# A change to a kernel

A Trainium2 kernel in raw Bass. Each change is traced through the code before it is run; then its result is given, and at the end why.

## The inputs

From the reference program:

~~~python
D_MODEL = 1024
BATCH = 1
SEQ = 1024
DEPTH = 1
DEC_BATCH = 1
DEC_SEQ = 2048
PAST_LEN = 128
N_META = 16
GRID_W = 64
Q_BLOCK = 128
ROPE_THETA = 10000.0
NORM_EPS = 1e-6
GQA_HEADS = 8
GQA_KV_HEADS = 2
GQA_HEAD_DIM = 64
GQA_WIDTH = GQA_HEADS * GQA_HEAD_DIM
MLA_HEADS = 8
MLA_Q_RANK = 256
MLA_KV_RANK = 128
MLA_NOPE_DIM = 64
MLA_ROPE_DIM = 32
MLA_V_DIM = 64
MLA_QK_DIM = MLA_NOPE_DIM + MLA_ROPE_DIM
MLA_WIDTH = MLA_HEADS * MLA_V_DIM
D_MIX = GQA_WIDTH + MLA_WIDTH
IN_SPLITS = (GQA_HEADS * GQA_HEAD_DIM,
             GQA_KV_HEADS * GQA_HEAD_DIM,
             GQA_KV_HEADS * GQA_HEAD_DIM,
             MLA_Q_RANK,
             MLA_KV_RANK,
             MLA_ROPE_DIM)
D_IN = 512 + 128 + 128 + 256 + 128 + 32
IN_SPLIT_POINTS = (512, 640, 768, 1024, 1152)
N_GROUPS = 4
EXPERTS_PER_GROUP = 8
N_EXPERTS = N_GROUPS * EXPERTS_PER_GROUP
TOP_K = 2
D_EXPERT = 256
MOE_BLOCK = 128
kernel_name = "hymba_gqa_mla_hier_moe_encoder"
~~~

The reference program's inputs, by name, type and shape:

~~~text
x_prompt: float32 [1, 1024, 1024]
x_sample: float32 [1, 2048, 1024]
meta_tokens: float32 [16, 1024]
norm_mix_g: float32 [1, 1024]
w_in: float32 [1, 1024, 1184]
gqa_q_norm_g: float32 [1, 64]
gqa_k_norm_g: float32 [1, 64]
mla_q_norm_g: float32 [1, 256]
mla_kv_norm_g: float32 [1, 128]
w_mla_q_up: float32 [1, 256, 768]
w_mla_kv_up: float32 [1, 128, 1024]
gqa_out_norm_g: float32 [1, 512]
mla_out_norm_g: float32 [1, 512]
w_out: float32 [1, 1024, 1024]
norm_ffn_g: float32 [1, 1024]
w_router_group: float32 [1, 1024, 4]
b_router_group: float32 [1, 4]
w_router_expert: float32 [1, 1024, 32]
b_router_expert: float32 [1, 32]
w_expert_gate: float32 [1, 32, 1024, 256]
w_expert_up: float32 [1, 32, 1024, 256]
w_expert_down: float32 [1, 32, 256, 1024]
norm_final_g: float32 [1024]
~~~

## The kernel

This version passes the check below. Parts that the changes do not touch are left out, as marked.

~~~python
import numpy as np
import concourse.bass as bass
from concourse import mybir
from contextlib import ExitStack
F32 = mybir.dt.float32
F32R = mybir.dt.float32r
I32 = mybir.dt.int32
U32 = mybir.dt.uint32
ALU = mybir.AluOpType
ACT = mybir.ActivationFunctionType
AX = mybir.AxisListType
P = 128
D = 1024
KC = D // P
# ... lines 15 to 17 left out
TILES = TOK // P
# ... lines 19 to 21 left out
GH, GKV, GD = 8, 2, 64
# ... lines 23 to 25 left out
ZG = 3
ZW = 396
D_PAD = ZG * ZW
# ... lines 29 to 34 left out
G, EPG, E = 4, 8, 32
# ... lines 36 to 39 left out
def stage_project(nc, t):
    BT = 2
    BW = BT * P
    ROUNDS = TILES // (2 * BT)
    TR = 1056
    with ExitStack() as ctx:
# ... lines 46 to 76 left out
        hsn = sb("hsn", [P, 12])
        hstd = sb("hstd", [P, 12])
        hr = sb("hr", [P, 12])
        tA = sb("tA", [P, 4, GD])
        qn = sb("qn", [P, 640])
        qs = sb("qs", [P, 640])
        kr_tmp = sb("kr_tmp", [P, 2 * RD])
        kr_hi = sb("kr_hi", [RD + 1, 2, BW], F32R)
        kr_lo = sb("kr_lo", [RD, 2, BW], F32R)
        cqT = sb("cqT", [P, 2, BW])
        ckvT = sb("ckvT", [P, BW])
        vst_g = sb("vst_g", [P, 2, BT, PAIRS, VC])
        vst_m = sb("vst_m", [P, BT, MH, VC])
        SIZES = [("qk_hi", 2 * 5 * BW), ("qk_lo", 2 * 5 * BW), ("mk_hi", 4 * BW), ("mk_lo", 4 * BW),
                 ("qn_hi", 4 * BW), ("qn_lo", 4 * BW), ("qr_hi", 2 * BW), ("qr_lo", 2 * BW), ("trin", 2 * TR)]
        stage = sb("stage", [P, sum(n for _, n in SIZES)])
        assert KC * D_PAD <= sum(n for _, n in SIZES)
        at = {}
        off = 0
        for name, n in SIZES:
            at[name] = stage[:, off:off + n]
            off += n
        qk_hi, qk_lo = [at[n].rearrange("p (b a n) -> p b a n", b=2, a=5) for n in ("qk_hi", "qk_lo")]
        mk_hi, mk_lo, qn_hi, qn_lo = [at[n].rearrange("p (a n) -> p a n", a=4) for n in ("mk_hi", "mk_lo", "qn_hi", "qn_lo")]
        qr_hi, qr_lo = [at[n].rearrange("p (a n) -> p a n", a=2) for n in ("qr_hi", "qr_lo")]
        trin = at["trin"].rearrange("p (s n) -> p s n", s=2)
        w_raw = stage[:, 0:KC * D_PAD].rearrange("p (c n) -> p c n", c=KC)
        psX = ps("psX", [P, 2, 512])
        psZ = ps("psZ", [P, ZG, 512])
        psR = ps("psR", [P, 3 * 512])
        setup = sem("setup")
        w_loaded = [sem(f"w_loaded{c}") for c in range(KC // 2)]
        up_loaded = sem("up_loaded")
        ones_stored = sem("ones_stored")
        consts = sem("consts")
        w_rounded, w_rest = sem("w_rounded"), sem("w_rest")
        x_loaded, xt_loaded = sem("x_loaded"), sem("xt_loaded")
        tab_loaded = [sem("tab_loaded0"), sem("tab_loaded1")]
        col_loaded = sem("col_loaded")
        std_ready, rstd_ready = sem("std_ready"), sem("rstd_ready")
        xt_rounded, xt_rest = sem("xt_rounded"), sem("xt_rest")
        z_psum, z_ready, sq_ready = sem("z_psum"), sem("z_ready"), sem("sq_ready")
        hs_ready, hstd_ready = sem("hs_ready"), sem("hstd_ready")
        rope_ready = sem("rope_ready")
        v_copied = sem("v_copied")
        tr_psum, tr_hi, tr_done = sem("tr_psum"), sem("tr_hi"), sem("tr_done")
        mla_psum, mla_a, mla_d, mla_rope = sem("mla_psum"), sem("mla_a"), sem("mla_d"), sem("mla_rope")
        stored_t = [sem("stored_t0"), sem("stored_t1")]
        stored_m = sem("stored_m")
        carrier, pool_carrier = sem("carrier"), sem("pool_carrier")
        FULL = [("v", 0), ("v", 1), ("k", 0), ("k", 1), ("n", 0), ("n", 1), ("r", 0), ("s", 0)]
        FIRST = [("v", 1), ("k", 0), ("k", 1)]
        BY_ACT, BY_DVE = "vkn", "knrs"
        def count(units, kinds):
            return sum(kind in kinds for kind, _ in units)
        def past(B, kinds):
# ... lines 133 to 138 stand in the diff
        block = ctx.enter_context(nc.Block())
        def place(k):
            return [(1, 1), (0, 0), (0, 1), (1, 0)][k]
        def tile_use(g, k):
            return 2 * g + (1 + k) // 2, (1 + k) % 2
        def rounds(engine, body):
            body(0, True, False)
            with engine.Fori(1, ROUNDS - 1) as g:
                body(g, False, False)
            body(ROUNDS - 1, False, True)
        def batch_of(g, k, first):
            if k == 1:
                return None if first else 2 * g - 1
            return 2 * g
        @block.sync
        def _(sp):
            def load_x(T):
                sp.dma_start(x[:, :], t["xall"][bass.ds(T * P, P), :]).then_inc(x_loaded, 16)
            def load_xt(T):
                sp.dma_start(x_raw[:, :, :], t["xallT"][bass.ds(T * P, P), :].rearrange("p (c n) -> p c n", c=KC)).then_inc(xt_loaded, 16)
            def load_tab(T, s):
                sp.dma_start(tab[:, s, :], t["rope_rows"][bass.ds(T * P, P), :]).then_inc(tab_loaded[s], 16)
            def load_cols(B):
                sp.dma_start(colc[:, :, :], t["rope_cols"].rearrange("k p n -> p k n")[:, :, bass.ds(B * BW, BW)]).then_inc(col_loaded, 16)
            def store_t(B, b):
                meta = B is None
                c = slice(P, P + META) if meta else slice(0, BW)
                n = META if meta else BW
                kc = bass.ds(0, META) if meta else bass.ds(B * BW + META, BW)
                out = []
                for kv in range(GKV):
                    r = slice(GD * kv, GD * kv + GD)
                    p = slice(2 * kv * GD, 2 * kv * GD + 2 * GD)
                    out += [(t["KGH"][p, kc].rearrange("(d r) n -> r d n", d=2),
                             qk_hi[r, b, 4, c].unsqueeze(1).broadcast_to([GD, 2, n])),
                            (t["KGL"][2 * kv:2 * kv + 2, 0:GD, kc].rearrange("d r n -> r d n"),
                             qk_lo[r, b, 4, c].unsqueeze(1).broadcast_to([GD, 2, n]))]
                out += [(t["KRH"][:, kc], kr_hi[:, b, c].bitcast(F32)), (t["KRL"][:, kc], kr_lo[:, b, c].bitcast(F32))]
                g = slice(0, PAIRS * VC)
                if meta:
                    out += [(t["V"][kc, g], vst_g[0:META, b, 1, :, :].rearrange("p h c -> p (h c)"))]
                else:
                    qc = bass.ds(B * BW, BW)
                    out += [(t["QGH"].rearrange("(j p) n -> p j n", p=P)[:, :, qc], qk_hi[:, b, 0:4, :]),
                            (t["QGL"].rearrange("(j p) n -> p j n", p=P)[:, :, qc], qk_lo[:, b, 0:4, :]),
                            (t["V"][kc, g].rearrange("(j p) c -> p j c", p=P),
                             vst_g[:, b, :, :, :].rearrange("p j h c -> p j (h c)"))]
                assert len(out) == (META_T if meta else STORES_T)
                for o, i in out:
                    sp.dma_start(o, i).then_inc(stored_t[b], 16)
            def store_m(B):
                meta = B is None
                c = slice(P, P + META) if meta else slice(0, BW)
                kc = bass.ds(0, META) if meta else bass.ds(B * BW + META, BW)
                out = [(t[name].rearrange("(j p) n -> p j n", p=P)[:, :, kc], tile[:, :, c])
                       for name, tile in (("KMH", mk_hi), ("KML", mk_lo))]
                g = slice(PAIRS * VC, NV * VC)
# ... lines 196 to 206 left out
            def batch_t(U, B, b):
                sp.wait_ge(tr_done, U + 1)
                sp.sem_inc(carrier, 1)
                sp.wait_ge(v_copied, U + 1)
                sp.sem_inc(carrier, 1)
                store_t(B, b)
            def batch_m(B):
                sp.wait_ge(mla_a, past(B, BY_ACT) + count(FIRST if B is None else FULL, BY_ACT))
                sp.sem_inc(carrier, 1)
                if B is None:
                    sp.wait_ge(mla_d, count(FIRST, BY_DVE))
# ... lines 218 to 252 left out
            def body(g, first, last):
                for k in range(4):
                    T = 4 * g + 1 + k
                    _, s = tile_use(g, k)
                    if k % 2 == 0:
                        batch_t(T - 1, None if first and k == 0 else (2 * g - 1 if k == 0 else 2 * g), place(k)[0])
                    if not (last and k >= 2):
                        sp.wait_ge(rope_ready, T + 1)
                        sp.sem_inc(carrier, 1)
                        load_tab(T + 2, s)
                    if not (last and k >= 1):
                        next_x(T + 3)
                    if k % 2 == 1:
                        B = batch_of(g, k, first)
                        batch_m(B)
                        if B is not None:
                            load_cols(B + 1)
            rounds(sp, body)
            batch_t(LAST, 2 * ROUNDS - 1, 1)
            batch_m(2 * ROUNDS - 1)
            sp.wait_ge(ones_stored, 16)
            sp.wait_ge(stored_t[0], 16 + 16 * STORES_T * ROUNDS)
            sp.wait_ge(stored_t[1], 16 * (META_T + STORES_T * ROUNDS))
            sp.wait_ge(stored_m, 16 * (META_M + STORES_M * 2 * ROUNDS))
        def wait_stored_t(engine, g, b):
            engine.wait_ge(stored_t[b], (16 if b == 0 else 16 * META_T) + 16 * STORES_T * g)
        def wait_stored_m(engine, B):
            if B is not None:
                engine.wait_ge(stored_m, 16 * META_M + 16 * STORES_M * B)
        @block.gpsimd
        def _(pool):
            def v_copy(T, s, b, j):
                pool.wait_ge(z_ready, 3 * T + 2)
                pool.sem_inc(pool_carrier, 1)
                for copy in range(2):
                    i = nc.gpsimd.tensor_copy(vst_g[:, b, j, copy:PAIRS:2, 0:VD],
                                              z[:, s, ZV:ZCQ].rearrange("p (h c) -> p h c", c=VD))
                i.then_inc(v_copied, 1)
            pool.sem_inc(stored_t[0], 16)
            nc.gpsimd.memset(vst_g[:, :, :, :, :], 1.0)
            pool.drain()
            v_copy(0, 0, 1, 1)
            def body(g, first, last):
                for k in range(4):
                    T = 4 * g + 1 + k
                    _, s = tile_use(g, k)
                    b, j = [(0, 0), (0, 1), (1, 0), (1, 1)][k]
                    if j == 0:
                        wait_stored_t(pool, g, b)
                        pool.sem_inc(pool_carrier, 1)
                    v_copy(T, s, b, j)
            rounds(pool, body)
        @block.scalar
        def _(act):
            def xt_round(T, s):
                act.wait_ge(xt_loaded, 16 * T + 16)
                nc.scalar.activation(xT_hi[:, s, :, :], x_raw[:, :, :], ACT.Copy).then_inc(xt_rounded, 1)
            def x_stats(T, s):
                act.drain()
                act.wait_ge(x_loaded, 16 * T + 16)
                nc.scalar.activation(junk[:, :], x[:, :], ACT.Square, accum_out=ssq[:, s:s + 1])
# ... lines 314 to 325 stand in the diff
                    if b == 1:
                        act.drain()
                        if some_before or isinstance(T, int) and T == 1:
                            act.wait_ge(hs_ready, T)
                        nc.scalar.activation(sq[:, 0:2 * ZW], z[:, s, 0:2 * ZW], ACT.Square).then_inc(sq_ready, 1)
                act.drain()
                nc.scalar.activation(sq[:, 2 * ZW:ZKR], z[:, s, 2 * ZW:ZKR], ACT.Square).then_inc(sq_ready, 1)
            def head_std(T):
                act.wait_ge(hs_ready, T + 1)
                nc.scalar.activation(hstd[:, :], hsn[:, :], ACT.Sqrt, bias=eps[:, 0:1]).then_inc(hstd_ready, 1)
            def tr_out(U, b, j):
                act.wait_ge(tr_psum, U + 1)
                cols = slice(j * P, j * P + P)
# ... lines 339 to 348 stand in the diff
                    bank = psX[:, u % 2, :]
                    two = bank.rearrange("p (a n) -> p a n", a=2)
                    pair = slice(2 * j, 2 * j + 2)
                    if kind == "n":
                        nc.scalar.activation(qn_hi[:, pair, :].bitcast(F32R), two, ACT.Copy, scale=MSCALE).then_inc(mla_a, 1)
                    elif kind == "k" and B is None:
                        nc.scalar.activation(mk_hi[:, pair, P:P + META].bitcast(F32R), two[:, :, 0:META], ACT.Copy).then_inc(mla_a, 1)
                    elif kind == "k":
                        nc.scalar.activation(mk_hi[:, pair, :].bitcast(F32R), two, ACT.Copy).then_inc(mla_a, 1)
                    else:
                        r = META if B is None else P
                        nc.scalar.activation(vst_m[0:r, j, :, 0:VD],
                                             bank[0:r, :].rearrange("p (h c) -> p h c", c=VD), ACT.Copy).then_inc(mla_a, 1)
            act.wait_ge(consts, 1)
            xt_round(0, 0)
            x_stats(0, 0)
            act.wait_ge(setup, 16 * 6)
            for c in range(KC):
                act.wait_ge(w_loaded[c // 2], 16)
                nc.scalar.activation(w_hi[:, c, :], w_raw[:, c, :], ACT.Copy, scale=g_mix[:, c:c + 1]).then_inc(w_rounded, 1)
            xt_round(1, 1)
            x_stats(1, 1)
            z_out(0, 0, some_before=False)
            head_std(0)
            act.wait_ge(z_psum, 3)
            xt_round(2, 0)
            x_stats(2, 0)
            def body(g, first, last):
# ... lines 377 to 386 stand in the diff
                    tr_out(T - 1, b, j)
                    if not (last and k >= 2):
                        xt_round(T + 2, s)
# ... lines 390 to 396 stand in the diff
                dve.wait_ge(xt_rounded, T + 1)
                nc.vector.tensor_tensor(xT_lo[:, s, :, :], x_raw[:, :, :], xT_hi[:, s, :, :].bitcast(F32),
                                        ALU.subtract).then_inc(xt_rest, 1)
            def x_rstd(T, s):
                dve.wait_ge(std_ready, T + 1)
                nc.vector.reciprocal(rstd[:, s:s + 1], std[:, s:s + 1]).then_inc(rstd_ready, 1)
            def tr_out(U, b, j):
                dve.wait_ge(tr_psum, U + 1)
                dve.wait_ge(tr_hi, U + 1)
                cols = slice(j * P, j * P + P)
                nc.vector.tensor_tensor(cqT[:, :, cols], psR[:, 640:896].rearrange("p (a n) -> p a n", a=2),
                                        g_cq[:, :].unsqueeze(2).broadcast_to([P, 2, P]), ALU.mult)
                nc.vector.tensor_scalar(ckvT[:, cols], psR[:, 896:1024], g_ckv[:, 0:1], None, ALU.mult)
                nc.vector.tensor_tensor(kr_lo[:, b, cols], psR[0:RD, 1024:1152], kr_hi[0:RD, b, cols].bitcast(F32),
                                        ALU.subtract)
                nc.vector.tensor_tensor(qk_lo[:, b, :, cols].bitcast(F32R), psR[:, 0:640].rearrange("p (a n) -> p a n", a=5),
                                        qk_hi[:, b, :, cols], ALU.subtract).then_inc(tr_done, 1)
            def reduce(T, n, s):
                dve.drain()
                dve.wait_ge(sq_ready, 2 * T + 1)
                nc.vector.tensor_reduce(hss[:, 0:10], sq[:, 0:640].rearrange("p (h c) -> p h c", c=GD), AX.X, ALU.add)
                dve.wait_ge(sq_ready, 2 * T + 2)
                nc.vector.tensor_reduce(hss[:, 10:11], sq[:, ZCQ:ZCKV], AX.X, ALU.add)
                nc.vector.tensor_reduce(hss[:, 11:12], sq[:, ZCKV:ZKR], AX.X, ALU.add)
                dve.drain()
                nc.vector.tensor_tensor(hsn[:, :], hss[:, :], inv_n[:, :], ALU.mult).then_inc(hs_ready, 1)
                dve.wait_ge(tab_loaded[s], 16 * n + 16)
                for j in range(4):
                    nc.vector.scalar_tensor_tensor(tA[:, j, :], tab[:, s, (j % 2) * GD:(j % 2) * GD + GD],
                                                   GSCALE if j < 2 else 1.0, g_rows[:, j, :], ALU.mult, ALU.mult)
            def rope(T, s):
                dve.wait_ge(hstd_ready, T + 1)
                nc.vector.reciprocal(hr[:, :], hstd[:, :])
                dve.drain()
                heads = z[:, s, 0:640].rearrange("p (h c) -> p h c", c=GD)
                nc.vector.tensor_tensor(qn[:, :].rearrange("p (h c) -> p h c", c=GD), heads,
                                        hr[:, 0:10].unsqueeze(2).broadcast_to([P, 10, GD]), ALU.mult)
                nc.vector.tensor_scalar(trin[:, s, 640:896], z[:, s, ZCQ:ZCKV], hr[:, 10:11], None, ALU.mult)
                nc.vector.tensor_scalar(trin[:, s, 896:1024], z[:, s, ZCKV:ZKR], hr[:, 11:12], None, ALU.mult)
                dve.drain()
                for lo, n, j in ((0, GH, 0), (512, GKV, 2)):
                    q3 = qn[:, lo:lo + n * GD].rearrange("p (h c) -> p h c", c=GD)
                    q4 = qn[:, lo:lo + n * GD].rearrange("p (h i two) -> p h i two", h=n, two=2)
                    s4 = qs[:, lo:lo + n * GD].rearrange("p (h i two) -> p h i two", h=n, two=2)
                    tb = tA[:, j + 1, :].rearrange("p (i two) -> p i two", two=2)
                    for e in range(2):
                        nc.vector.tensor_tensor(s4[:, :, :, e], q4[:, :, :, 1 - e],
                                                tb[:, :, e].unsqueeze(1).broadcast_to([P, n, GD // 2]), ALU.mult)
                    dst = trin[:, s, lo:lo + n * GD].rearrange("p (h c) -> p h c", c=GD)
                    nc.vector.tensor_tensor(dst, q3, tA[:, j, :].unsqueeze(1).broadcast_to([P, n, GD]), ALU.mult)
                kr = z[:, s, ZKR:D_IN].rearrange("p (i two) -> p i two", two=2)
                ks = kr_tmp[:, 0:RD].rearrange("p (i two) -> p i two", two=2)
                sn = tab[:, s, 160:192].rearrange("p (i two) -> p i two", two=2)
                for e in range(2):
                    nc.vector.tensor_tensor(ks[:, :, e], kr[:, :, 1 - e], sn[:, :, e], ALU.mult)
                nc.vector.tensor_tensor(kr_tmp[:, RD:2 * RD], z[:, s, ZKR:D_IN], tab[:, s, 128:160], ALU.mult)
# ... lines 453 to 467 stand in the diff
                        dve.wait_ge(mla_a, acts)
                    two = psX[:, u % 2, :].rearrange("p (a n) -> p a n", a=2)
                    pair = slice(2 * j, 2 * j + 2)
                    if kind == "k":
                        c = slice(P, P + META) if B is None else slice(0, BW)
                        src = two[:, :, 0:META] if B is None else two
                        i = nc.vector.tensor_tensor(mk_lo[:, pair, c].bitcast(F32R), src, mk_hi[:, pair, c], ALU.subtract)
                    elif kind == "n":
                        i = nc.vector.scalar_tensor_tensor(qn_lo[:, pair, :].bitcast(F32R), two, MSCALE, qn_hi[:, pair, :],
                                                           ALU.mult, ALU.subtract)
                    elif kind == "r":
                        i = nc.vector.tensor_tensor(qr_lo[:, :, :], two, colc[:, 0, :].unsqueeze(1).broadcast_to([P, 2, BW]), ALU.mult)
                    else:
                        i = nc.vector.tensor_tensor(qr_hi[:, :, :], two, colc[:, 1, :].unsqueeze(1).broadcast_to([P, 2, BW]), ALU.mult)
                    i.then_inc(mla_d, 1)
            def mla_rope_out():
                dve.drain()
                nc.vector.tensor_tensor(qr_lo[:, :, :], qr_lo[:, :, :], qr_hi[:, :, :], ALU.add)
                dve.drain()
                nc.vector.tensor_copy(qr_hi[:, :, :].bitcast(F32R), qr_lo[:, :, :])
                dve.drain()
                nc.vector.tensor_tensor(qr_lo[:, :, :].bitcast(F32R), qr_lo[:, :, :], qr_hi[:, :, :],
                                        ALU.subtract).then_inc(mla_rope, 1)
            nc.vector.memset(eps[:, :], EPS).then_inc(consts, 1)
            nc.vector.memset(kr_hi[RD:RD + 1, :, :].bitcast(F32), 1.0)
            nc.vector.memset(vst_m[:, :, :, :], 1.0)
            dve.drain()
            xt_lo(0, 0)
            x_rstd(0, 0)
            dve.wait_ge(setup, 16 * 6)
            for c in range(KC):
                dve.wait_ge(w_rounded, c + 1)
                nc.vector.scalar_tensor_tensor(w_lo[:, c, :], w_raw[:, c, :], g_mix[:, c:c + 1], w_hi[:, c, :].bitcast(F32),
                                               ALU.mult, ALU.subtract).then_inc(w_rest, 1)
            xt_lo(1, 1)
            x_rstd(1, 1)
            reduce(0, 0, 0)
            rope(0, 0)
            xt_lo(2, 0)
            x_rstd(2, 0)
            def body(g, first, last):
                for k in range(4):
# ... lines 510 to 535 stand in the diff
                        pe.wait_ge(z_ready, 3 * T - 2 + b)
                    n = 0
                    for c in range(KC):
                        for xx, ww in ((xT_hi, w_hi), (xT_hi, w_lo), (xT_lo, w_hi)):
# ... lines 540 to 546 stand in the diff
                    pe.wait_ge(tr_done, U)
                for j in range(9):
# ... lines 549 to 566 stand in the diff
                    if kind == "v":
                        r = META if B is None else P
                        i = nc.tensor.matmul(bank[0:r, :], ckvT[:, j * P:j * P + r], w_vup[:, :], start=True, stop=True)
                    else:
                        c = slice(P, P + META) if B is None else slice(0, BW)
                        n = META if B is None else BW
                        for e in range(2):
                            if kind == "k":
                                q = 2 * j + e
                                i = nc.tensor.matmul(bank[:, e * BW:e * BW + n], w_kup[:, q * P:q * P + P], ckvT[:, c],
                                                     start=True, stop=True)
                            else:
                                q = 2 * j + e + {"n": 0, "r": 4, "s": 6}[kind]
                                for h in range(2):
                                    i = nc.tensor.matmul(bank[:, e * BW:e * BW + n], w_qup[:, h, q * P:q * P + P], cqT[:, h, c],
                                                         start=h == 0, stop=h == 1)
                    i.then_inc(mla_psum, 1)
            pe.wait_ge(setup, 16 * 6)
            pe.wait_ge(w_rest, KC)
            zz(0, 0, some_before=False)
            pe.wait_ge(up_loaded, 16 * 3)
            def body(g, first, last):
# ... lines 589 to 601 stand in the diff
            return ctx.enter_context(nc.sbuf_tensor("b_" + name, shape, dt))
        def ps(name, shape):
            return ctx.enter_context(nc.psum_tensor("b_" + name, shape, F32))
        def sem(name):
            return ctx.enter_context(nc.semaphore("b_" + name))
        q0 = [sb(f"q0_{s}", [P, TOK], F32R) for s in range(2)]
        q1 = [sb(f"q1_{s}", [P, TOK], F32R) for s in range(2)]
        k0 = [sb(f"k0_{s}", [P, KEYS], F32R) for s in range(2)]
        k1 = [sb(f"k1_{s}", [P, KEYS], F32R) for s in range(2)]
        v = [sb(f"v_{s}", [P, TILES + 1, VC]) for s in range(2)]
        v_hi = [sb(f"v_hi_{s}", [P, TILES, VC], F32R) for s in range(2)]
        v_lo = [sb(f"v_lo_{s}", [P, TILES, VC], F32R) for s in range(2)]
        v_meta = [sb(f"v_meta_{s}", [P, VC], F32R) for s in range(2)]
        M_HI, M_LO, M_HI2 = [slice(k, k + META) for k in (0, 32, 64)]
        ident = sb("ident", [P, P])
        zeros = sb("zeros", [P, 256])
        NP = 4
        POOL_EVERY = 8
        prob = sb("prob", [P, NP, W])
        p_hi = sb("p_hi", [P, NP, W], F32R)
        p_lo = sb("p_lo", [P, NP, W], F32R)
        oT = sb("oT", [VC, 2, W])
        rden = sb("rden", [P, SUP])
        ost = sb("ost", [P, 2, SUP, VD])
        mx_s = sb("mx_s", [P, DEC_SEQ // P, 4])
        mx_p = sb("mx_p", [P, SEQ // P, 2])
        nmx = sb("nmx", [P, TILES])
        nmx_m = sb("nmx_m", [P, TILES])
        nmxT = sb("nmxT", [TILES, P], F32R)
        psS = ps("psS", [P, 2, W])
        psM = ps("psM", [P, 2, 512])
        psK = ps("psK", [P, TILES * META])
        psO = ps("psO", [P, 2, W])
        psT = ps("psT", [P, 512])
        ident_loaded = sem("ident_loaded")
        cleared = sem("cleared")
        cleared_rows = sem("cleared_rows")
        ld_s = [sem("sample_loaded0"), sem("sample_loaded1")]
        ld_p = [sem("prompt_loaded0"), sem("prompt_loaded1")]
        s_psum = sem("s_psum")
        p_ready = sem("p_ready")
        lo_ready = sem("lo_ready")
        lo_ready_pool = sem("lo_ready_pool")
        v_ready = sem("v_ready")
        pv_done = sem("pv_done")
        ot_ready = sem("ot_ready")
        t_psum = sem("t_psum")
        t_free = sem("t_free")
        o_ready = sem("o_ready")
        o_stored = [sem("o_stored0"), sem("o_stored1")]
        m_psum = sem("m_psum")
        m_free = sem("m_free")
        k_psum = sem("k_psum")
        nmx_ready = sem("nmx_ready")
        row_made = sem("row_made")
        row_loaded = sem("row_loaded")
        pool_carrier = sem("pool_carrier")
        carrier = sem("carrier")
        ITEMS = []
        BLOCKS_END = []
        for base, n in ((SEQ, DEC_SEQ), (0, SEQ)):
            for qc in range(base, base + n, W):
                ch = [(META + base + c * P, P, (base + c * P) // P) for c in range(n // P)] + [(0, META, TILES)]
                for c, (kc, kn, vc) in enumerate(ch):
# ... lines 666 to 669 left out
        END_OF = {j: b for b, (j, _) in enumerate(BLOCKS_END)}
# ... lines 671 to 684 left out
        def loads_seen(i, gqa, part):
            v_loads = 1 if part == "s" else 2
# ... lines 687 to 692 left out
        def o_store(engine, h, b):
            engine.wait_ge(o_ready, h * NB + b + 1)
            if engine is not nc.scalar:
# ... lines 696 to 710 left out
        def _(sp):
            def load(h, i, s, gqa, part):
                if part == "s":
                    q, k, sm = slice(SEQ, TOK), slice(META + SEQ, KEYS), ld_s[s]
                else:
                    q, k, sm = slice(0, SEQ), slice(0, META + SEQ), ld_p[s]
# ... lines 717 to 740 left out
                if part == "s":
# ... lines 742 to 764 left out
            def head(h, i, s, gqa, nxt, last):
# ... lines 766 to 768 left out
                kind = gqa if not isinstance(h, int) else h + 2 < GH
                if more:
                    sp.wait_ge(pv_done, h * NI + SAMPLE_LAST + 1 + NP)
                    load(h + 2, i + 1, s, kind, "s")
                row(h + 1, 1 - s, nxt)
                if more:
                    sp.wait_ge(pv_done, h * NI + NI + NP)
                    sp.sem_inc(carrier, 1)
                    load(h + 2, i + 1, s, kind, "p")
# ... lines 778 to 780 left out
        def _(pool):
            def split(n, i, s, gqa):
                for sm, part, chunks in ((ld_s[s], "s", [slice(SEQ // P, TILES)]),
                                         (ld_p[s], "p", [slice(0, SEQ // P)])):
                    pool.drain()
                    pool.wait_ge(sm, loads_seen(i, gqa, part))
# ... lines 787 to 789 left out
                    if part == "p":
# ... lines 791 to 794 left out
                    if part == "p":
# ... lines 796 to 925 left out
        def _(pe):
            def qk(h, s, gqa, j):
                qc, kc, kn, _, _, _ = ITEMS[j]
                pe.wait_ge(p_ready, h * NI + j + 1)
                q, k = slice(qc, qc + W), slice(kc, kc + kn)
                passes = ([(k0, q0, P), (k1, q1, GD + 1)] if gqa else
                          [(k0, q0, QKD + 1), (k0, q1, QKD), (k1, q0, QKD)])
                for n, (kk, qq, r) in enumerate(passes):
# ... lines 934 to 936 left out
            def pv(h, s, j, b):
                _, _, _, vc, first, last = ITEMS[j]
# ... lines 939 to 947 left out
                if first:
                    pe.wait_ge(ot_ready, h * NB + b + 1)
                slot = (s * NI + j) % NP
                if ITEMS[j][2] == META:
                    nc.tensor.matmul(psO[0:VC, b % 2, :], v_meta[s][:, :], p_hi[:, slot, :],
                                     start=first, stop=last).then_inc(pv_done, 1)
                    return
                for n, (vv, pp) in enumerate(((v_hi, p_hi), (v_lo, p_hi), (v_hi, p_lo))):
                    m = nc.tensor.matmul(psO[0:VC, b % 2, :], vv[s][:, vc, :], pp[:, slot, :],
                                         start=first and n == 0, stop=last and n == 2)
# ... lines 958 to 1029 left out
def stage_mix_out(nc, t, logits, mix, mix_loaded):
    with ExitStack() as ctx:
# ... lines 1032 to 1259 left out
        def _(pe):
            def o_turn(T, s, first=False):
                pe.wait_ge(os_ready, T + 1)
                if not first:
# ... lines 1264 to 1268 left out
            def y_of(T, s):
# ... lines 1270 to 1272 left out
                for c in range(KC):
                    if isinstance(T, int) and T == 0:
                        pe.wait_ge(w_lo_ready, c + 1)
                    for k, (a, w) in enumerate(((oT_hi, w_hi), (oT_lo, w_hi), (oT_hi, w_lo))):
# ... lines 1277 to 1303 left out
            o_turn(0, 0, first=True)
# ... lines 1305 to 1325 left out
def stage_route(nc, t, logits, eb, idx, gates):
    with ExitStack() as ctx:
# ... lines 1328 to 1333 left out
        HN = N // 2
# ... lines 1335 to 1363 left out
        before = sb("before", [P, N + 1, E])
# ... lines 1365 to 1404 left out
        def _(pe):
            pe.wait_ge(both_ready, 1)
            pe.wait_ge(loaded, 16 * 6)
            for h in range(2):
                part = slice(h * HN * E, (h + 1) * HN * E)
                nc.tensor.matmul(psR[:, h, 0:HN * E], tri[:, :], both[:, part], start=True, stop=True)
                i = nc.tensor.matmul(psT[:, h, 0:HN * E], ones[:, :], both[:, part], start=True, stop=True)
# ... lines 1412 to 1420 left out
        def _(dve):
# ... lines 1422 to 1493 left out
            for h in range(2):
                part = slice(h * HN * E, (h + 1) * HN * E)
                nc.vector.tensor_tensor(base[:, part], psR[:, h, 0:HN * E],
# ... lines 1497 to 1500 left out
            for k, pick in enumerate((pick1, pick2)):
# ... lines 1502 to 1511 left out
            for k in range(2):
                for h in range(2):
                    part = slice(h * HN, (h + 1) * HN)
                    nc.vector.tensor_tensor(in_blk[:, k, part, 1, :], cols[:, 0:BLOCKS].unsqueeze(1).broadcast_to([P, HN, BLOCKS]),
                                            blk_f[:, k, part].unsqueeze(2).broadcast_to([P, HN, BLOCKS]), ALU.is_equal)
                    nc.vector.tensor_tensor(in_row[:, k, part, :], cols[:, :].unsqueeze(1).broadcast_to([P, HN, P]),
                                            row_f[:, k, part].unsqueeze(2).broadcast_to([P, HN, P]), ALU.is_equal)
                    dve.drain()
                    nc.vector.tensor_tensor(in_blk[:, k, part, 0, :], in_blk[:, k, part, 1, :],
                                            tok[:, part].unsqueeze(2).broadcast_to([P, HN, BLOCKS]), ALU.mult)
                    dve.drain()
                    nc.vector.tensor_tensor(in_blk[:, k, part, 1, :], in_blk[:, k, part, 1, :],
                                            gate[:, part, 2 + k].unsqueeze(2).broadcast_to([P, HN, BLOCKS]),
# ... lines 1525 to 1553 left out
def stage_experts(nc, t, eb, idx, gates):
    with ExitStack() as ctx:
# ... lines 1556 to 1611 left out
        def _(sp):
            sp.dma_start(ident[:, :], t["ident"]).then_inc(ident_loaded, 16)
            sp.sem_inc(y_psum, WS)
            def body(b, j, s):
                new = sp.value_load(eb[0:1, bass.ds(b + NEW_AT, 1)], min_val=0, max_val=1)
                with sp.If(new > 0):
# ... lines 1618 to 1621 left out
                    for k, name in enumerate(("w_gate", "w_up")):
# ... lines 1623 to 1635 left out
        def _(pool):
# ... lines 1637 to 1644 left out
            def add(b, s, added):
                if added is not None:
# ... lines 1647 to 1714 left out
        def _(dve):
# ... lines 1716 to 1730 left out
            def wd_rest(b, s):
                w = dve.value_load(eb[0:1, bass.ds(b + SLOT_AT, 1)], min_val=0, max_val=WS - 1)
                dve.wait_ge(wd_rounded, b + 1)
                c = slice(s * HC, (s + 1) * HC)
# ... lines 1735 to 1747 left out
        def _(pe):
# ... lines 1749 to 1773 left out
            def body(b, j, s):
# ... lines 1775 to 1781 left out
                for c in range(HK):
                    for a, ww in ((xT_hi, wg_hi), (xT_hi, wg_lo), (xT_lo, wg_hi)):
                        i = nc.tensor.matmul(psG[:, s, :], a[:, c, :], ww[:, c, :], start=False,
                                             stop=c == HK - 1 and ww is wg_hi and a is xT_lo)
                i.then_inc(g_psum, 1)
                some_before = not isinstance(b, int) or b > 0
                if some_before:
# ... lines 1789 to 1791 left out
                if some_before:
# ... lines 1793 to 1859 left out
def hymba_trunk(nc, t):
# ... lines 1861 to 1863 left out
    with ExitStack() as ctx:
# ... lines 1865 to 1868 left out
        with ExitStack() as inner:
            mix = {n: inner.enter_context(nc.sbuf_tensor("c_" + n, shape, F32))[tuple(slice(None) for _ in shape)]
# ... lines 1871 to 1937 left out
def kernel(**inputs):
# ... lines 1939 to 1942 left out
    t = {n: nc.dram_tensor(n, a.shape, mybir.dt.from_np(a.dtype), kind="ExternalInput").ap()
         for n, a in arrays.items()}
    t["out"] = nc.dram_tensor("out", (TOK, D), F32, kind="ExternalOutput").ap()
# ... lines 1946 to 1948 left out
~~~

## The check

Each version is built for the chip and then run in the instruction-level simulator with its race detector on. The run must end, and the outputs must be finite and agree with the reference within bounds. A version can fail by a data race, a semaphore race, a deadlock, NaN or inf, wrong values, a read of memory that it has not written, or a refusal by the build. The simulator fills memory that was never written with NaN and refuses most reads of bytes that still belong to an earlier tile. The race detector takes semaphore waits and drains, with what follows from them, as order. Queue order serves between TensorE's matmuls and transposes, except in the row-tile case below; on another engine it does not order a compute instruction's write after an earlier compute instruction's read, whatever the distance. It also counts as data races, when nothing orders them, two engines on one PSUM bank and 32-partition quadrant, reads included; two matmuls from different row tiles of one tiling mode into one bank and quadrant; and two Pool instructions in which different Q7 cores both read or both write the same 16 partitions, the cores being counted from each operand's start partition. A wait on an engine's compute instruction covers its earlier compute instructions. Most reads of SBUF or PSUM bytes last written under another tensor's name are refused, padding included.

## Change 1, to the kernel above

~~~diff
--- before.py
+++ after.py
@@ -133,6 +133,7 @@
             if B is None:
                 return 0
             return count(FIRST, kinds) + B * count(FULL, kinds)
+        UPS_AT = (20, 37, 54, 3 * ZG * KC)
         STORES_T, STORES_M = 9, 7
         META_T, META_M = 7, 3
         LAST = TILES
@@ -314,12 +315,14 @@
                 act.drain()
                 nc.scalar.activation(std[:, s:s + 1], ssq[:, s:s + 1], ACT.Sqrt, scale=1.0 / D,
                                      bias=eps[:, 0:1]).then_inc(std_ready, 1)
-            def z_out(T, s, some_before=True):
+            def z_out(T, s, some_before=True, ups=()):
                 act.wait_ge(rstd_ready, T + 1)
                 if some_before:
                     act.wait_ge(rope_ready, T - 1)
                     act.wait_ge(v_copied, T - 1)
                 for b in range(ZG):
+                    if ups:
+                        mla_out(*ups, slice(2 * b, 2 * b + 2))
                     act.wait_ge(z_psum, 3 * T + b + 1)
                     c = slice(b * ZW, b * ZW + ZW)
                     nc.scalar.activation(z[:, s, c], psZ[:, b, 0:ZW], ACT.Copy, scale=rstd[:, s:s + 1]).then_inc(z_ready, 1)
@@ -339,10 +342,11 @@
                 nc.scalar.activation(qk_hi[:, b, :, cols].bitcast(F32R), psR[:, 0:640].rearrange("p (a n) -> p a n", a=5),
                                      ACT.Copy)
                 nc.scalar.activation(kr_hi[0:RD, b, cols], psR[0:RD, 1024:1152], ACT.Copy).then_inc(tr_hi, 1)
-            def mla_out(B):
+            def mla_out(B, part):
                 units = FIRST if B is None else FULL
-                wait_stored_m(act, B)
-                for u, (kind, j) in enumerate(units):
+                if part.start == 0:
+                    wait_stored_m(act, B)
+                for u, (kind, j) in list(enumerate(units))[part]:
                     if kind not in BY_ACT:
                         continue
                     act.wait_ge(mla_psum, past(B, "vknrs") + u + 1)
@@ -377,10 +381,8 @@
                 for k in range(4):
                     T = 4 * g + 1 + k
                     _, s = tile_use(g, k)
-                    z_out(T, s, some_before=not (first and k == 0))
+                    z_out(T, s, some_before=not (first and k == 0), ups=(batch_of(g, k, first),) if k % 2 == 1 else ())
                     head_std(T)
-                    if k % 2 == 1:
-                        mla_out(batch_of(g, k, first))
                     b, j = place(k)
                     if j == 0:
                         wait_stored_t(act, g, b)
@@ -390,7 +392,7 @@
                         x_stats(T + 2, s)
             rounds(act, body)
             tr_out(LAST, 1, 1)
-            mla_out(2 * ROUNDS - 1)
+            mla_out(2 * ROUNDS - 1, slice(0, 8))
         @block.vector
         def _(dve):
             def xt_lo(T, s):
@@ -453,15 +455,16 @@
                 dve.drain()
                 nc.vector.tensor_tensor(trin[:, s, 1024:1056], kr_tmp[:, 0:RD], kr_tmp[:, RD:2 * RD], ALU.add)
                 nc.vector.tensor_tensor(trin[:, s, 0:640], trin[:, s, 0:640], qs[:, :], ALU.add).then_inc(rope_ready, 1)
-            def mla_out(B):
-                wait_stored_m(dve, B)
+            def mla_out(B, part):
+                if part.start == 0:
+                    wait_stored_m(dve, B)
                 units = FIRST if B is None else FULL
-                if B is not None:
+                if B is not None and part.stop == 8:
                     dve.wait_ge(col_loaded, 16 * B + 16)
                 acts = past(B, BY_ACT)
                 for u, (kind, j) in enumerate(units):
                     acts += kind in BY_ACT
-                    if kind not in BY_DVE:
+                    if kind not in BY_DVE or not part.start <= u < part.stop:
                         continue
                     dve.wait_ge(mla_psum, past(B, "vknrs") + u + 1)
                     if kind in BY_ACT:
@@ -510,26 +513,26 @@
                     T = 4 * g + 1 + k
                     n, s = tile_use(g, k)
                     b, j = place(k)
-                    reduce(T, n, s)
                     if k % 2 == 1:
                         B = batch_of(g, k, first)
-                        mla_out(B)
-                        if B is not None:
-                            mla_rope_out()
+                        mla_out(B, slice(0, 8))
+                    reduce(T, n, s)
                     if j == 0:
                         wait_stored_t(dve, g, b)
                     tr_out(T - 1, b, j)
+                    if k % 2 == 1 and B is not None:
+                        mla_rope_out()
                     rope(T, s)
                     if not (last and k >= 2):
                         xt_lo(T + 2, s)
                         x_rstd(T + 2, s)
             rounds(dve, body)
             tr_out(LAST, 1, 1)
-            mla_out(2 * ROUNDS - 1)
+            mla_out(2 * ROUNDS - 1, slice(0, 8))
             mla_rope_out()
         @block.tensor
         def _(pe):
-            def zz(T, s, some_before=True):
+            def zz(T, s, some_before=True, ups=None):
                 pe.wait_ge(xt_rest, T + 1)
                 for b in range(ZG):
                     if some_before:
@@ -540,7 +543,11 @@
                             i = nc.tensor.matmul(psZ[:, b, 0:ZW], xx[:, s, c, :], ww[:, c, b * ZW:b * ZW + ZW],
                                                  start=n == 0, stop=n == 3 * KC - 1)
                             n += 1
-                    i.then_inc(z_psum, 1)
+                            if n == 3 * KC:
+                                i.then_inc(z_psum, 1)
+                            done = b * 3 * KC + n
+                            if ups is not None and done in UPS_AT:
+                                mla(*ups, slice(2 * UPS_AT.index(done), 2 * UPS_AT.index(done) + 2))
             def tr(U, s, some_before=True):
                 pe.wait_ge(rope_ready, U + 1)
                 if some_before:
@@ -549,18 +556,19 @@
                     w = P if j < 8 else RD
                     i = nc.tensor.transpose(psR[0:w, j * P:j * P + P], trin[:, s, j * P:j * P + w], ident[:, :])
                 i.then_inc(tr_psum, 1)
-            def mla(B, U):
+            def mla(B, U, part):
                 units = FIRST if B is None else FULL
-                pe.wait_ge(tr_done, U + 1)
-                if B is not None:
-                    pe.wait_ge(mla_d, past(B, BY_DVE))
+                if part.start == 0:
+                    pe.wait_ge(tr_done, U + 1)
+                    if B is not None:
+                        pe.wait_ge(mla_d, past(B, BY_DVE))
                 acts, dves = past(B, BY_ACT), past(B, BY_DVE)
                 freed = []
                 for kind, _ in units:
                     acts += kind in BY_ACT
                     dves += kind in BY_DVE
                     freed.append((mla_d, dves) if kind in BY_DVE else (mla_a, acts))
-                for u, (kind, j) in enumerate(units):
+                for u, (kind, j) in list(enumerate(units))[part]:
                     if u >= 2:
                         pe.wait_ge(*freed[u - 2])
                     bank = psX[:, u % 2, :]
@@ -589,13 +597,12 @@
                 for k in range(4):
                     T = 4 * g + 1 + k
                     _, s = tile_use(g, k)
-                    zz(T, s)
-                    if k % 2 == 1:
-                        mla(batch_of(g, k, first), T - 2)
+                    ups = (batch_of(g, k, first), T - 2) if k % 2 == 1 else None
+                    zz(T, s, ups=ups)
                     tr(T - 1, 1 - s, some_before=not (first and k == 0))
             rounds(pe, body)
             tr(LAST, LAST % 2)
-            mla(2 * ROUNDS - 1, LAST)
+            mla(2 * ROUNDS - 1, LAST, slice(0, 8))
 def stage_attend(nc, t, mix, mix_loaded):
     with ExitStack() as ctx:
         def sb(name, shape, dt=F32):
~~~

### Trace

1. Hunks in order.
 - `UPS_AT = (20, 37, 54, 3 * ZG * KC)` is a new Python tuple.
 - ACT `z_out` takes `ups` and calls `mla_out` for units 2b and 2b+1 before the `z_psum` wait of bank b.
 - ACT `mla_out` takes `part`, with `wait_stored_m` only at start 0. It touches psX, `mla_a`, mk_hi, qn_hi and vst_m.
 - The ACT body drops the call after `head_std`. The tail uses `slice(0, 8)`.
 - DVE `mla_out` takes `part`. In the body it moves ahead of `reduce`, and `mla_rope_out` moves behind `tr_out`.
 - PE `zz` takes `ups`, moves the `z_psum` increment inside the loop and calls `mla` in parts. `mla` keeps its entry waits at start 0. The tail passes `slice(0, 8)`.

2. Does `UPS_AT` reach every unit once? KC = 8 and ZG = 3, so a bank has 24 matmuls and `done` runs 1..72. 20 falls in b=0 (n=20), 37 in b=1 (n=13), 54 in b=2 (n=6) and 72 at b=2, n=24. The indices 0..3 give units 0-1, 2-3, 4-5 and 6-7. FULL has 8 units. FIRST has 3, so its parts give v1,k0, then k1, then two empty lists. Every unit is issued once.

3. Does ACT cover its own units with only three parts? b = 0,1,2 gives units 0-5. In FULL these are v,v,k,k,n,n, and units 6 and 7 are r and s, absent from `BY_ACT = "vkn"`. `ups=(None,)` is a non-empty tuple, so `if ups:` also holds for the first batch. ACT issues 6 increments of `mla_a` per full batch and 3 for FIRST, as `past` counts.

4. `z_psum`: `n += 1`, then `if n == 3 * KC: i.then_inc(z_psum, 1)`, still on the bank's last matmul and before the `mla` call at 72. Three per tile, matching `3 * T + b + 1`.

5. Can the interleaved matmuls spoil the open psZ group? At done 20 the group in psZ bank 0 is open while `mla` writes `psX[:, u % 2, :]` with `start=True`. The Trainium skill's PSUM page limits what a first matmul clears to the bank that holds its output. psX is [P, 2, 512] fp32, two whole banks, and psZ has three of its own, so the bits of the open group survive. Both kinds contract over full 128-row operands, so no row tiles mix.

6. Deadlock, first odd trip: g=0, k=1, T=2, B=None, U=0. PE at done 20 waits `tr_done` ≥ 1. DVE gives it in `tr_out(0)` of trip T=1, which needs PE `tr(0)` (after `zz(1)`) and ACT `tr_out(0)`, both in trip 1. PE issues units 0,1. ACT in `z_out(2)` has passed `rope_ready` ≥ 1 and takes v1, k0, then z bank 0. PE at 37 waits freed[0] = (mla_a, 1), which is met. ACT takes k1 before `z_psum` of bank 1, which PE reaches at 48 without needing more. DVE needs `mla_a` 2 and 3 for k0 and k1; both arrive. It closes.

7. Middle trip: T=8, B=2 (g=1, k=3), U=6. PE at 20 waits `tr_done` ≥ 7, from trip 7, and `mla_d` ≥ 2+6*2 = 14, the earlier batches. At 37, units 2,3 wait `mla_a` for the v units, which ACT drains before z bank 0. At 54, units 4,5 wait for DVE's two k units. Those need ACT's units 2,3, taken before its bank 1 wait. At 72, units 6,7 wait for DVE's n units, which need ACT's units 4,5, taken before its bank 2 wait. `z_psum` for bank 2 was already attached. PE's bank waits `z_ready` ≥ 3T-2+b = 22..24 were all met in trip 7. No cycle so far.

8. Could DVE, now sitting in `mla_out` before `reduce(T)`, starve ACT? Inside `z_out(T)` ACT waits `rstd_ready` T+1 (DVE trip T-2) and `hs_ready` ≥ T, from `reduce(T-1)` in the previous trip. Only `head_std(T)` needs `reduce(T)`, and by then ACT has done all its units, so DVE gets through r and s. DVE also waits `col_loaded` 16*B+16 at entry. SP issues `load_cols(B)` after `batch_m(B-1)` in trip T-2, whose printed needs come from trip T-2. The end of `batch_m` and the body of `next_x` are left out; the order of their calls is unchanged. No new circle shows.

9. cqT and ckvT: `tr_out(T-1)` at k odd is place (0,0) or (1,0) and overwrites columns 0:128, while `mla` reads both tiles. DVE runs `mla_out(B, slice(0, 8))` first, and its last unit waits `mla_psum` for unit s, or for k1 as third in FIRST. That is the last PE unit, so every read has finished before the overwrite. The order of this pair survives the move of `reduce`.

10. psX banks between engines: for k and n, DVE waits `mla_a` for that very unit before reading, and PE reuses the bank only after `freed[u - 2]`, which names `mla_d` for k, n, r and s and `mla_a` for v. Units 0,1 of a batch follow `mla_d` ≥ `past(B, BY_DVE)`, covering r and s of the previous batch. For B=0 that is ≥ 2, both k units of FIRST; k1 was in bank 0, k0 in bank 1. No two engines meet in a bank.

11. Does dropping the stored wait on later parts free a write too early? ACT mk_hi and qn_hi writes of units 2-5 come after the wait at unit 0 in ACT's own program, so the wait precedes them all. DVE calls only `slice(0, 8)`, which includes both entry waits.

12. Same-engine hazards on DVE, where order needs a wait or drain: `mla_rope_out` opens with `dve.drain()`, covering the qr_lo and qr_hi writes of `mla_out`. Their next overwrite follows `wait_stored_m`, behind SP's stores of the old batch. `reduce` still opens with a drain, so tA, hss and hsn overwrites stay behind `rope(T-1)`; ACT's hsn read is covered by `hstd_ready` in that rope. `tr_out` reads none of what `reduce` writes, and its last cqT and qk_lo writes lie behind drains. `rope(T)` writes trin slot s after `tr_out(T-1)` saw `tr_psum` ≥ T, later than the slot's reader `tr(T-2)`.

13. On ACT, the interleaved units write none of z, sq or ssq, and the drain before `sq` at b=1 still follows the bank 0 and 1 writes. mk_hi overlays w_raw in `stage`; ACT's first such write follows `mla_psum`, and PE had waited `w_rest` ≥ KC. The vst_m memset is behind a drain and `rstd_ready`. First reads are thus safe.

14. Last trip and tail: the final odd tile is T = 4(ROUNDS-1)+4 = LAST with B = 2*ROUNDS-2. Then the three engines process batch 2*ROUNDS-1 with `slice(0, 8)`: PE after `tr(LAST)`, ACT and DVE after `tr_out(LAST)`. Counts end at 3+6*2*ROUNDS for `mla_a` on every reader. Each semaphore keeps one incrementing engine.

15. Forecast: no fault was found. The riskiest new access is the `mla` matmul into psX in the middle of an open psZ group with waits inside; separate banks and ACT's `mla_out` ahead of each `z_psum` wait close it. What remains is the unseen part of SP's `batch_m`.

Verdict before the run: it passes the check (chance of passing: 90 in 100).

### Result

The version passed the check. It also gave the right result on a Trainium2 chip.

## Why change 1 passed

A near version failed with a data race:

~~~text
RaceCondition: Single-core race (core 0)
WRITE(a_cqT) without proper synchronization with prior op READ(a_cqT) which is PE instruction #422, but this WRITE is only synchronized with PE instructions through #415.
Prior Instruction I-2463 :  PE Matmult out=[dt.float32@a_psX_set+768:[[1024, 128], [1, 256]]] in=[dt.float32@a_cqT_set:[[512, 128], [1, 256]], dt.float32@a_w_qup_set+896:[[2048, 128], [1, 128]]] start_tensor_calc=True stop_tensor_calc=False tile_size=(128, 128) tile_position=(0, 0) 
[cut]
~~~

From that version to this one (the hunks that bear on the fault; 2 others are left out):

~~~diff
--- before.py
+++ after.py
@@ -134,4 +134,5 @@
                 return 0
             return count(FIRST, kinds) + B * count(FULL, kinds)
+        UPS_AT = (20, 37, 54, 3 * ZG * KC)
         STORES_T, STORES_M = 9, 7
         META_T, META_M = 7, 3
@@ -517,5 +516,5 @@
                     if k % 2 == 1:
                         B = batch_of(g, k, first)
-                        mla_out(B, slice(0, 6))
+                        mla_out(B, slice(0, 8))
                     reduce(T, n, s)
                     if j == 0:
@@ -523,5 +522,4 @@
                     tr_out(T - 1, b, j)
                     if k % 2 == 1 and B is not None:
-                        mla_out(B, slice(6, 8))
                         mla_rope_out()
                     rope(T, s)
@@ -546,7 +544,9 @@
                                                  start=n == 0, stop=n == 3 * KC - 1)
                             n += 1
-                    i.then_inc(z_psum, 1)
-                    if ups is not None:
-                        mla(*ups, slice(2 * b, 2 * b + 2))
+                            if n == 3 * KC:
+                                i.then_inc(z_psum, 1)
+                            done = b * 3 * KC + n
+                            if ups is not None and done in UPS_AT:
+                                mla(*ups, slice(2 * UPS_AT.index(done), 2 * UPS_AT.index(done) + 2))
             def tr(U, s, some_before=True):
                 pe.wait_ge(rope_ready, U + 1)
@@ -601,6 +601,4 @@
                     zz(T, s, ups=ups)
                     tr(T - 1, 1 - s, some_before=not (first and k == 0))
-                    if ups is not None:
-                        mla(*ups, slice(6, 8))
             rounds(pe, body)
             tr(LAST, LAST % 2)
~~~

The easiest place to break is `cqT`. On odd k, DVE's `tr_out(T - 1, b, j)` has j = 0 and overwrites columns 0:128, which PE's `mla` units still read.

In the near version DVE called `mla_out(B, slice(0, 6))`, then `tr_out`, then `mla_out(B, slice(6, 8))`. PE issued units 6 and 7 after `tr(T - 1, ...)`. DVE's `tr_psum` wait therefore could not cover them.

The message's reader is in unit s. `a_psX_set+768` is bank 1 plus 256, and `a_w_qup_set+896` is q = 7, h = 0. Unit r has four matmuls and this is the third of s, the seventh after `tr`; #422 is seven past #415, so #415 is likely the last transpose.

Here `mla_out(B, slice(0, 8))` precedes `tr_out`. Its wait on `mla_psum` for unit s covers every `cqT` read. The entry 72 in `UPS_AT` also puts units 6 and 7 before `tr`, so the `tr_psum` wait covers them a second time.

The stated check gives the rule: a wait on an engine's compute instruction covers its earlier compute instructions. The result reports both a simulator pass and a correct chip run.

The trace in hindsight. Step 9 decided it, though it omitted the second cover, `tr_psum`. Steps 6 and 7 trace the waits without a cycle.

False words:
- Step 8, "SP issues load_cols(B) after batch_m(B-1)": not for B = 0, since `if B is not None` skips the call in trip T = 2. That load stands in left-out lines.
- Step 14, "Each semaphore keeps one incrementing engine": `stored_t[0]` gets `pool.sem_inc(stored_t[0], 16)` and SP's DMA increments.
- Step 14, "final odd tile": 4(ROUNDS-1)+4 is even; k is odd.

Steps 8 and 15 leave part of `batch_m` unseen. The pass settles that doubt and the deadlock doubt for this version.

To carry over. When a consumer's work is split or moved around a buffer overwrite, check that the overwriting engine has waited for the last reader unit, either directly, through a later compute instruction on the reader's queue, or through what follows from other waits and drains.
